# A change to a kernel

A Trainium2 kernel in raw Bass for eight cores. Each change is traced through the code before it is run; then its result is given, and at the end why.

## The inputs

From the reference program:

~~~python
D_MODEL = 1024
BATCH = 8
SEQ = 2048
DEPTH = 2
N_EVEN = (DEPTH + 1) // 2
N_ODD = DEPTH // 2
CONV_DIM = D_MODEL // 2
CONV_WIDTH = 3
HGRN_HEADS = 4
HGRN_EXPAND = 128
HGRN_HEAD_V = (D_MODEL // 2) // HGRN_HEADS
HGRN_KEY_DIM = HGRN_HEADS * HGRN_EXPAND
HGRN_VAL_DIM = HGRN_HEADS * HGRN_HEAD_V
HGRN_CHUNK = 64
EVEN_SPLITS = [CONV_DIM] * 3 + [HGRN_KEY_DIM] * 2 + [HGRN_VAL_DIM] * 2
EVEN_IN = sum(EVEN_SPLITS)
EVEN_MIX = CONV_DIM + HGRN_VAL_DIM
RET_HEADS = 4
RET_HEAD_K = D_MODEL // RET_HEADS
RET_HEAD_V = 2 * RET_HEAD_K
RET_K_DIM = RET_HEADS * RET_HEAD_K
RET_V_DIM = RET_HEADS * RET_HEAD_V
RET_CHUNK = 128
ROPE_BASE = 10000.0
ODD_SPLITS = [RET_K_DIM, RET_K_DIM, RET_V_DIM, RET_V_DIM]
ODD_IN = sum(ODD_SPLITS)
FFN_HIDDEN = -(-(8 * D_MODEL) // (3 * 256)) * 256
EPS = 1e-6
def setup_inputs(seed: int = 0) -> dict:
    key = jax.random.key(seed)
    ks = jax.random.split(key, 16)
    f32 = jnp.float32
    def dense(k, shape, fan_in):
        return jax.random.normal(k, shape, f32) * (fan_in ** -0.5)
    def gain(k, shape):
        return 1.0 + 0.02 * jax.random.normal(k, shape, f32)
    return {
        "x": jax.random.normal(ks[0], (BATCH, SEQ, D_MODEL), f32),
        "positions": jnp.broadcast_to(jnp.arange(SEQ, dtype=jnp.int32), (BATCH, SEQ)),
        "norm_mix_w": gain(ks[1], (DEPTH, D_MODEL)),
        "norm_ffn_w": gain(ks[2], (DEPTH, D_MODEL)),
        "norm_final_w": gain(ks[3], (D_MODEL,)),
        "even_w_in": dense(ks[4], (N_EVEN, D_MODEL, EVEN_IN), D_MODEL),
        "conv_w": dense(ks[5], (N_EVEN, CONV_WIDTH, CONV_DIM), CONV_WIDTH),
        "hgrn_lb_logits": 0.1 * jax.random.normal(ks[6], (N_EVEN + 1, HGRN_KEY_DIM), f32),
        "hgrn_norm_w": gain(ks[7], (N_EVEN, HGRN_VAL_DIM)),
        "even_w_out": dense(ks[8], (N_EVEN, EVEN_MIX, D_MODEL), EVEN_MIX),
        "odd_w_in": dense(ks[9], (N_ODD, D_MODEL, ODD_IN), D_MODEL),
        "ret_norm_w": gain(ks[10], (N_ODD, RET_V_DIM)),
        "odd_w_out": dense(ks[11], (N_ODD, RET_V_DIM, D_MODEL), RET_V_DIM),
        "ffn_w_in": dense(ks[12], (DEPTH, D_MODEL, 2 * FFN_HIDDEN), D_MODEL),
        "ffn_w_out": dense(ks[13], (DEPTH, FFN_HIDDEN, D_MODEL), FFN_HIDDEN),
    }
~~~

## The kernel

This version passes the check below. Parts that the changes do not touch are left out, as marked.

~~~python
import math
import numpy as np
import concourse.bass as bass
import concourse.mybir as mybir
from concourse.bass_utils import run_bass_kernel_spmd
F32 = mybir.dt.float32
BF16 = mybir.dt.bfloat16
I32 = mybir.dt.int32
AF = mybir.ActivationFunctionType
ALU = mybir.AluOpType
D = 1024
KD = 8
FF = 2816
SL = 2048
T = SL // 128
GS = 512
NG = SL // GS
TPG = GS // 128
NJ = 4 * NG
NU = 4 * NG
NT = 4 * T
NR = 4 * NG
EPS = 1e-6
TWO_PI = 2.0 * math.pi
CW1 = 6.28125
CW2 = TWO_PI - CW1
ARENA = 16144
NS = 12
NXN = 3
NOT = 3
HS, HB, LNC = 48, 52, 56
ROPE = 18
EV, F0, RT, F1, FIN = 0, 1, 2, 3, 4
def ffn_groups():
    return [[0, 1], [2, 3, 4], [5, 6, 7], [8, 9, 10]]
def weight_schedule():
    L = []
    def in_tile(tag, name, pieces):
        L.append((tag, "in", name, pieces))
    def out_tile(tag, name, r0):
        L.append((tag, "out", name, r0))
    def half_tile(tag, name, k0, c0):
        L.append((tag, "half", name, (k0, c0)))
    for cp in range(2):
        for nm in "acb":
# ... lines 46 to 54 left out
    def ffn(l):
        for grp in ffn_groups():
            for jp in grp:
                in_tile(("ffg", l, jp), ("ffn_w_in", l), [(jp * 256, 256)])
                in_tile(("ffu", l, jp), ("ffn_w_in", l), [(FF + jp * 256, 256)])
            for jp in grp:
                out_tile(("ffo", l, jp), ("ffn_w_out", l), jp * 256)
# ... lines 62 to 91 left out
class Signal:
    def __init__(self, nc, name, values):
        self.sem = nc.semaphore(name).__enter__()
        self.name = name
        self.n = 0
        self.values = values
    def mark(self, ins, *event, by=1):
        self.n += by
        ins.then_inc(self.sem, by)
        self.values[(self.name,) + event] = self.n
        return self.n
    def at(self, *event):
        return self.values.get((self.name,) + event, 1)
class Banks:
    def __init__(self, nc, values):
        self.ps = [nc.psum_tensor("pm%d" % i, [128, 512], F32).__enter__() for i in range(8)]
        self.full = [Signal(nc, "bank_full%d" % i, values) for i in range(8)]
        self.free = [Signal(nc, "bank_free%d" % i, values) for i in range(8)]
        self.where = {}
    def take(self, pe, bank, *use):
        self.where[use] = bank
        pe.wait_ge(self.free[bank], self.full[bank].n)
        return self.ps[bank]
    def fill(self, ins, *use):
        self.full[self.where[use]].mark(ins, *use)
    def release(self, ins, *use):
        ins.then_inc(self.free[self.where[use]].sem, 1)
    def of(self, *use):
        return self.ps[self.where[use]]
    def filled(self, *use):
        b = self.where[use]
        return self.full[b], self.full[b].at(*use)
    def freed(self, *use):
        b = self.where[use]
        return self.free[b], self.full[b].at(*use)
class Engine:
    def __init__(self, e):
        self.e = e
        self.past = {}
    def wait_ge(self, signal, value):
        if self.past.get(signal.name, 0) < value:
            self.e.wait_ge(signal.sem, value)
            self.past[signal.name] = value
class Norm:
    def __init__(self, p):
        self.p = p
        self.n = 0
    def step(self):
        n = self.n
        self.n += 1
        if n < T:
            yield ("ms", self.p, n)
        if 1 <= n < T + 1:
            yield ("scale", self.p, n - 1)
        if 3 <= n < T + 3:
            yield ("flip", self.p, n - 3)
    def upto(self, t):
        while self.n < t + 4:
            yield from self.step()
def program_steps():
    np0, npf, np1, npg = Norm(EV), Norm(F0), Norm(RT), Norm(F1)
    count = {"gate_up": 0, "rope": 0}
    def gate_up(l, norm, gi, li, jp, ci, g, begin=False):
        yield from norm.upto(g * TPG + TPG - 1)
        yield ("gate_up", l, gi, li * 2 + ci, jp, ci, g, count["gate_up"] % 2)
        count["gate_up"] += 1
        if begin:
            return
        if norm.n < T + 3:
            yield from norm.step()
        elif l == 0:
            yield ("rope", count["rope"])
            count["rope"] += 1
    def norm_step():
        for s in np0.step():
            yield s
            if s[0] == "scale" and s[2] >= 8:
                yield ("load", 1 if s[2] < T - 1 else 2)
    def job(name, j):
        if 0 <= j < NJ:
            yield (name, j)
    yield from np0.upto(TPG - 1)
    for u in range(NU):
        g = u % 8 // 2
        if u < 8:
            while np0.n < g * TPG + TPG + 3:
                yield from norm_step()
            yield from norm_step()
        yield ("conv", u)
        if u == 3:
            yield ("bounds",)
        if u < 7:
            yield from norm_step()
        elif u == 7:
            yield ("used", [(nm, 0) for nm in "acb"])
        elif u % 2 == 0:
            yield from job("prod", u // 2 - 5)
            yield ("proj", u // 2 - 4)
        else:
            yield ("log", u // 2 - 4)
            yield ("exp", u // 2 - 4)
    yield ("conv_end",)
    yield ("used", [(nm, 1) for nm in "acb"])
    yield ("recurrence",)
    for i in range(T + 2):
        j = i + TPG
        yield from job("prod", j - 1)
        if 1 <= i <= T:
            yield ("rec", i - 1)
        yield from job("proj", j)
        if NJ - 4 <= j < NJ:
            yield ("used", [("qf", j % 4)])
        npf_steps = list(npf.step()) if i >= 3 else []
        for s in npf_steps:
            if s[0] != "ms":
                yield s
        if 1 <= i <= T:
            yield ("y", i - 1)
        if i < T:
            yield ("gate", i)
        yield from job("log", j)
        if i < T:
            yield ("V", i)
        if i == T + 1:
            yield ("even_end",)
            for ci in range(2):
                yield from gate_up(0, npf, 0, 0, 0, ci, 0, begin=True)
        if i >= 2:
            yield ("yflip", i - 2)
# ... lines 221 to 249 left out
    def rotary(n):
        r = n + 6
        if r < 4 * NR:
            yield ("rotary", r // 4, r % 4)
            if r % 16 == 15:
                yield ("used", [("rq", r // 16), ("rk", r // 16)])
    def before_retention(t):
        yield from np1.step()
        if 8 <= t < 14:
            yield from rotary(t - 14)
    yield ("ffn", 0)
    yield from ffn(0, npf, before_retention, begun=(0,))
# ... lines 262 to 290 left out
    def final(t):
        yield ("final", t)
    yield ("ffn", 1)
    yield from ffn(1, npg, final, begun=(0,))
    yield ("final", T)
class Arena:
    def __init__(self, t, nelem):
        self.t = t
        self.off = 0
        self.top = nelem
    def reset(self, off=0):
        self.off = off
    def f(self, n):
        o = self.off
        self.off += (n + 15) // 16 * 16
        assert self.off <= self.top, (self.off, self.top)
        return self.t[:, o:o + n]
    def b(self, n):
        return self.f((n + 1) // 2).bitcast(BF16)[:, 0:n]
    def f_top(self, n):
        self.top -= (n + 15) // 16 * 16
        assert self.off <= self.top, (self.off, self.top)
        return self.t[:, self.top:self.top + n]
def emit(values):
    nc = bass.Bass("TRN2", target_bir_lowering=False, dynamic_dma_scratch_size=4096)
    dr = {}
    def din(name, shape, dt=F32):
        dr[name] = nc.dram_tensor(name, shape, dt, kind="ExternalInput").ap()
# ... lines 319 to 332 left out
    out_d = nc.dram_tensor("out", [SL, D], F32, kind="ExternalOutput").ap()
    xv = dr["x"].rearrange("(t p) d -> p t d", p=128)
    ov = out_d.rearrange("(t p) d -> p t d", p=128)
    def sbt(name, shape, dt):
        return nc.sbuf_tensor(name, shape, dt).__enter__()
# ... lines 338 to 352 left out
    nst = sbt("nst", [128, 64], F32)
    AR = Arena(sbt("arena", [128, ARENA], F32), ARENA)
    qs, th, lg, ex = (AR.f(GS) for _ in range(4))
    edge = AR.f(4 * 48).rearrange("p (h c) -> p h c", h=4)
    G = AR.f(4 * T).rearrange("p (h c) -> p h c", h=4)
# ... lines 358 to 372 left out
    for _ in range(2):
# ... lines 374 to 407 left out
    def sig(name):
        return Signal(nc, name, values)
    x_in = [sig("x_in%d" % t) for t in range(T)]
# ... lines 411 to 416 left out
    ident_ok, half_ok, mean_sq, xn_ok = sig("ident_ok"), sig("half_ok"), sig("mean_sq"), sig("xn_ok")
# ... lines 418 to 425 left out
    bk = Banks(nc, values)
    w_done = {}
    order = list(program_steps())
    def slot(tag):
        return windex[tag] % NS
    def w_at(tag):
        return w_in[slot(tag)], 16 * (windex[tag] // NS + 1)
    def w_cols(tag):
        return ring[:, slot(tag), :].rearrange("p (k c) -> p k c", k=8)
    def w_half(tag):
        return ring[:, slot(tag), :].rearrange("p (k c) -> p k c", k=4)
    def w_rows(tag):
        return ring[:, slot(tag), :].rearrange("p (r c) -> p r c", r=2)
    def h_ready(p, t):
        if p == EV:
            return x_in[t], 16
        return bk.freed(*{F0: ("mix_out", t, 1), RT: ("down", 0, 3, t, 1), F1: ("ret_out", NT - T + t, 1), FIN: ("down", 1, 3, t, 1)}[p])
    def xn_ready(p, t):
        return (xn_dve, xn_dve.at(t)) if p == EV and t < TPG else (xn_ok, xn_ok.at(p, t))
    def unit(u):
        return u // 8, u % 8 // 2, u % 2
    def tensor_program(eng):
        pe = Engine(eng)
        rot = {"pm": 0, "flip": 0, "any": 0, "rec": 0, "ret": 0}
        def bank6():
            rot["pm"] += 1
            return (rot["pm"] - 1) % 6
        def bank2():
            rot["flip"] += 1
            return 6 + (rot["flip"] - 1) % 2
        def bank8():
            rot["any"] += 1
            return (rot["any"] - 1) % 8
        def bank7():
            rot["rec"] += 1
            return (rot["rec"] - 1) % 7
        def bank_ret():
            rot["ret"] += 1
            return (0, 1, 5)[(rot["ret"] - 1) % 3]
        def project(out, lhs, rhs, use):
            n = len(lhs)
            for i in range(n):
                mm = eng.matmul(out, lhsT=lhs[i], rhs=rhs[i], start=i == 0, stop=i == n - 1)
            bk.fill(mm, *use)
        def flip(out, src, n, use):
            for k in range(n):
                tr = eng.transpose(out=out[:, k * 128:(k + 1) * 128], in_=src[:, k * 128:(k + 1) * 128], identity=ident[:])
            bk.fill(tr, *use)
        def hn_cols(g):
            return [hnT[:, k, g * GS:(g + 1) * GS] for k in range(KD)]
        def hn_rows(t):
            return [hnT[:, k, t * 128:(t + 1) * 128] for k in range(KD)]
        stage = "even"
        for s in order:
            if s[0] in ("ffn", "recurrence", "retention"):
                stage = s[0]
            elif s[0] == "flip":
                _, p, t = s
                pt = bk.take(pe, {"even": bank8, "recurrence": bank7, "ffn": bank2, "retention": lambda: 6}[stage](), "flip", p, t)
                pe.wait_ge(ident_ok, ident_ok.at())
                pe.wait_ge(*xn_ready(p, t))
                flip(pt[:, :].bitcast(BF16), xn[t % NXN][:], KD, ("flip", p, t))
            elif s[0] == "conv":
                u = s[1]
                cp, g, ci = unit(u)
                pe.wait_ge(*bk.freed("flip", EV, g * TPG + TPG - 1))
                cs = slice(ci * 128, (ci + 1) * 128)
                for nm in "acb":
                    w = w_cols((nm, cp))
                    p = bk.take(pe, bank8(), "conv", nm, u)
                    pe.wait_ge(*w_at((nm, cp)))
                    project(p[:, 0:GS], [w[:, k, cs] for k in range(KD)], hn_cols(g), ("conv", nm, u))
                    w_done[(nm, cp)] = ("conv", nm, u)
            elif s[0] == "proj":
                j = s[1]
                g, hh = j // 4, j % 4
                w = w_cols(("qf", hh))
                pe.wait_ge(*w_at(("qf", hh)))
                pq = bk.take(pe, bank8() if stage == "even" else bank7(), "q", j)
                project(pq[:, 0:GS], [w[:, k, 0:128] for k in range(KD)], hn_cols(g), ("q", j))
                pf = bk.take(pe, bank8() if stage == "even" else bank7(), "f", j)
                project(pf[:, 0:GS], [w[:, k, 128:256] for k in range(KD)], hn_cols(g), ("f", j))
                w_done[("qf", hh)] = ("f", j)
            elif s[0] in ("V", "gate"):
                nm, t = s
                tag = "hi" if nm == "V" else "hg"
                p = bk.take(pe, bank7(), nm, t)
                for i in range(2):
                    pe.wait_ge(*w_at((tag, i)))
                    w_done[(tag, i)] = (nm, t)
                project(p[:, :], hn_rows(t), [w_half((tag, k // 4))[:, k % 4, :] for k in range(KD)], (nm, t))
            elif s[0] == "scores":
                t = s[1]
                g = t // TPG
                b, lo = g % 2, (t % TPG) * 128
                q_, k_ = qt[b], kt[b]
                if t < T - 1:
                    pt = bk.take(pe, bank7(), "k_flip", t)[:, :].bitcast(BF16)
                    pe.wait_ge(kt_ok, kt_ok.at(4 * g + 3))
                    for hh in range(4):
                        tr = eng.transpose(out=pt[:, hh * 128:(hh + 1) * 128], in_=k_[:, hh, lo:lo + 128], identity=ident[:])
                    bk.fill(tr, "k_flip", t)
                pv = bk.take(pe, bank7(), "scores", t)[:, :].rearrange("p (h i) -> p h i", h=4)
                pe.wait_ge(kt_ok, kt_ok.at(4 * g + 3))
                pe.wait_ge(qt_ok, qt_ok.at(4 * g + 3))
# ... lines 531 to 534 left out
            elif s[0] == "rec":
                t = s[1]
                g = t // TPG
                b, sl = g % 2, slice((t % TPG) * 128, (t % TPG + 1) * 128)
                po = bk.take(pe, 7, "o", t)
# ... lines 540 to 563 left out
            elif s[0] == "mix_out":
                _, t, half = s
                p = bk.take(pe, bank7(), "mix_out", t, half)
                pe.wait_ge(*bk.freed("conv", "b", NU - 1))
                for i in range(4):
                    pe.wait_ge(*w_at(("eo", i)))
                    w_done[("eo", i)] = ("mix_out", t, half)
                pe.wait_ge(*bk.freed("yflip", t))
# ... lines 572 to 574 left out
            elif s[0] == "gate_up":
                _, l, gi, c, jp, ci, g, _ = s
                cs = slice(ci * 128, (ci + 1) * 128)
                pe.wait_ge(*bk.freed("flip", F0 if l == 0 else F1, g * TPG + TPG - 1))
                for nm in ("ffg", "ffu"):
                    w = w_cols((nm, l, jp))
                    p = bk.take(pe, bank6(), nm, l, gi, c, g)
                    pe.wait_ge(*w_at((nm, l, jp)))
                    project(p[:, 0:GS], [w[:, k, cs] for k in range(KD)], hn_cols(g), (nm, l, gi, c, g))
                    w_done[(nm, l, jp)] = (nm, l, gi, c, g)
            elif s[0] == "down":
# ... lines 586 to 588 left out
                for half in range(2):
                    p = bk.take(pe, bank6(), "down", l, gi, t, half)
                    for j in range(nk):
                        pe.wait_ge(*bk.freed("ffu", l, gi, j, t // TPG))
                    for jp in grp:
                        pe.wait_ge(*w_at(("ffo", l, jp)))
                        w_done[("ffo", l, jp)] = ("down", l, gi, t, half)
                    project(p[:, :], [aT[:, j, t * 128:(t + 1) * 128] for j in range(nk)],
                            [w_rows(("ffo", l, grp[j // 2]))[:, j % 2, half * 512:(half + 1) * 512] for j in range(nk)],
                            ("down", l, gi, t, half))
            elif s[0] == "rotary":
                _, G_, part = s
                hh, g = G_ // 4, G_ % 4
                tag = ("r" + "qk"[part // 2], hh)
                pe.wait_ge(*bk.freed("flip", RT, g * TPG + TPG - 1))
                p = bk.take(pe, bank6() if stage == "ffn" else bank_ret(), "rotary", G_, part)
                pe.wait_ge(*w_at(tag))
                w = w_cols(tag)[:, :, (part % 2) * 128:(part % 2 + 1) * 128]
                project(p[:, 0:GS], [w[:, k, :] for k in range(KD)], hn_cols(g), ("rotary", G_, part))
                w_done[tag] = ("rotary", G_, part)
            elif s[0] in ("ret_v", "ret_g"):
# ... lines 610 to 612 left out
                p = bk.take(pe, bank_ret(), s[0], n)
                pe.wait_ge(*bk.freed("flip", RT, t))
                for i in range(2):
                    pe.wait_ge(*w_at((nm, hh, i)))
                    w_done[(nm, hh, i)] = (s[0], n)
                project(p[:, :], hn_rows(t), [w_half((nm, hh, k // 4))[:, k % 4, :] for k in range(KD)], (s[0], n))
# ... lines 619 to 646 left out
            elif s[0] == "ret_flip":
                n = s[1]
                pt = bk.take(pe, 6, "ry_flip", n)[:, 0:256].bitcast(BF16)
                pe.wait_ge(ys_ok, ys_ok.at(n))
                flip(pt, y_sb[n % 2], 4, ("ry_flip", n))
            elif s[0] == "ret_out":
                _, n, half = s
                hh = n // T
                p = bk.take(pe, bank_ret(), "ret_out", n, half)
                pe.wait_ge(*bk.freed("ry_flip", n))
                for i in range(2):
                    pe.wait_ge(*w_at(("ro", hh, i)))
                    w_done[("ro", hh, i)] = ("ret_out", n, half)
                project(p[:, :], [yT[n % 2][:, j, :] for j in range(4)],
                        [w_rows(("ro", hh, j // 2))[:, j % 2, half * 512:(half + 1) * 512] for j in range(4)],
                        ("ret_out", n, half))
    def scalar_program(eng):
        act = Engine(eng)
        cpk_in.mark(eng.dma_start(out=cpk[:], in_=dr["c_small"]), by=16)
        ident_in.mark(eng.dma_start(out=ident_f[:], in_=dr["c_ident"]), by=16)
        def last_tap(u):
            cp, g, ci = unit(u)
            act.wait_ge(*bk.freed("conv", "c", u))
            if u >= 2:
                act.wait_ge(*bk.freed("conv", "b", u - 2))
            tap = cvw[:, 8 + 2 * cp + ci:9 + 2 * cp + ci]
            tc_ok.mark(eng.activation(out=tcv[u % 2], in_=ub[ci][g % 2][:, 2:2 + GS], func=AF.Copy, scale=tap), u)
        junk_last = (mean_sq, 0)
        sgt_last = [None, None]
        for s in order:
            if s[0] == "ms" or (s[0] == "final" and s[1] < T):
                p, t = (s[1], s[2]) if s[0] == "ms" else (FIN, s[1])
                act.wait_ge(*h_ready(p, t))
                if p > EV:
                    act.wait_ge(*xn_ready(p - 1, t))
                act.wait_ge(*junk_last)
                sq = eng.activation(out=junk[:], in_=h[:, t, :], func=AF.Square, scale=1.0, accum_out=nst[:, t:t + 1])
                junk_last = mean_sq, mean_sq.mark(sq, p, t)
            elif s[0] == "conv":
                u = s[1]
                cp, g, ci = unit(u)
                if u >= 4:
                    act.wait_ge(*bk.freed("conv", "b", u - 4))
                if g > 0:
                    act.wait_ge(*bk.freed("conv", "c", u - 2))
                    u_edge.mark(eng.activation(out=ub[ci][g % 2][:, 0:2], in_=ub[ci][1 - g % 2][:, GS:GS + 2], func=AF.Copy, scale=1.0), u)
                act.wait_ge(*bk.filled("conv", "a", u))
                cp_ = eng.activation(out=ub[ci][g % 2][:, 2:2 + GS], in_=bk.of("conv", "a", u)[:, 0:GS], func=AF.Copy, scale=1.0)
                bk.release(cp_, "conv", "a", u)
                if u > 0:
                    last_tap(u - 1)
            elif s[0] == "bounds":
                act.wait_ge(lb_dve, lb_dve.at("diff"))
                lb_act.mark(eng.activation(out=small[:, 40:44], in_=small[:, 36:40], func=AF.Sigmoid, scale=1.0), "sig")
                lb_act.mark(eng.activation(out=small[:, 44:48], in_=small[:, 36:40], func=AF.Sigmoid, scale=-1.0), "one_minus")
                act.wait_ge(lb_dve, lb_dve.at("half"))
                lb_act.mark(eng.activation(out=small[:, 56:60], in_=small[:, 48:52], func=AF.Ln, scale=1.0), "ln")
            elif s[0] == "conv_end":
                last_tap(NU - 1)
            elif s[0] == "proj":
                j = s[1]
                act.wait_ge(*bk.filled("q", j))
                if j >= 1:
                    act.wait_ge(qt_ok, qt_ok.at(j - 1))
                bk.release(eng.activation(out=qs, in_=bk.of("q", j)[:, 0:GS], func=AF.Silu, scale=1.0), "q", j)
                act.wait_ge(*bk.filled("f", j))
                if j >= 1:
                    act.wait_ge(kt_ok, kt_ok.at(j - 1))
                bk.release(eng.activation(out=th, in_=bk.of("f", j)[:, 0:GS], func=AF.Tanh, scale=0.5), "f", j)
            elif s[0] == "log":
                j = s[1]
# ... lines 718 to 720 left out
                act.wait_ge(*bk.freed("f", j))
                ln = eng.activation(out=lg, in_=th, func=AF.Ln, scale=small[:, HS + hh:HS + hh + 1], bias=small[:, HB + hh:HB + hh + 1])
                lg_ok.mark(ln, j)
            elif s[0] == "exp":
                j = s[1]
                g, hh = j // 4, j % 4
                act.wait_ge(ex_ok, ex_ok.at(j))
                act.wait_ge(act_step, act_step.mark(eng.activation(out=lg, in_=ex, func=AF.Exp, scale=-1.0)))
                up = eng.activation(out=ex, in_=ex, func=AF.Exp, scale=1.0, bias=small[:, LNC + hh:LNC + hh + 1])
                exp_ok.mark(up, j)
                g1 = G[:, hh, 4 * g:4 * g + 4]
                act.wait_ge(gsum_ok, gsum_ok.at(j))
                gexp_ok.mark(eng.activation(out=g1, in_=g1, func=AF.Exp, scale=1.0), j)
            elif s[0] == "V":
                t = s[1]
                act.wait_ge(*bk.filled("V", t))
                if t == 0:
                    act.wait_ge(*bk.freed("conv", "b", NU - 1))
                bk.release(eng.activation(out=V_c[t % 2], in_=bk.of("V", t)[:, :], func=AF.Copy, scale=1.0), "V", t)
            elif s[0] == "gate":
# ... lines 741 to 759 left out
            elif s[0] == "gate_up":
# ... lines 761 to 766 left out
                sgt_last[i2] = ("ffu", l, gi, c, g)
            elif s[0] == "rope" and s[1] < 4 * ROPE and s[1] % ROPE in (11, 17):
                n = s[1]
                cb = n // ROPE
                act.wait_ge(rope_dve, rope_dve.at(n - 1))
                to = (sinT if n % ROPE == 11 else cosT)[:, cb * 512:(cb + 1) * 512]
                rope_sin.mark(eng.activation(out=to, in_=xn[0][:].bitcast(F32), func=AF.Sin, scale=1.0), n)
            elif s[0] == "ret_v":
                n = s[1]
                act.wait_ge(*bk.filled("ret_v", n))
                bk.release(eng.activation(out=V_sb[n % 2], in_=bk.of("ret_v", n)[:, :], func=AF.Copy, scale=1.0), "ret_v", n)
            elif s[0] == "ret_flip":
                n = s[1]
                act.wait_ge(*bk.filled("ry_flip", n))
                pt = bk.of("ry_flip", n)[:, 0:256].bitcast(BF16)
                cp = eng.activation(out=yT[n % 2], in_=pt.rearrange("p (j c) -> p j c", j=4), func=AF.Copy, scale=1.0)
                bk.release(cp, "ry_flip", n)
            elif s[0] == "ret_norm":
                n = s[1]
                bn = bnst[n % 2]
                act.wait_ge(*bk.filled("r_o", n))
                act.wait_ge(rstd_ok, rstd_ok.at(n))
                if n > 0:
                    act.wait_ge(ys_ok, ys_ok.at(n - 1))
                yy = eng.activation(out=y1, in_=bk.of("r_o", n)[:, :], func=AF.Identity, scale=bn[:, 11:12], bias=bn[:, 12:13])
                bk.release(yy, "r_o", n)
            elif s[0] == "ret_g":
                n = s[1]
                act.wait_ge(*bk.filled("ret_g", n))
                if n >= 2:
                    act.wait_ge(ys_ok, ys_ok.at(n - 2))
                bk.release(eng.activation(out=gsb[n % 2], in_=bk.of("ret_g", n)[:, :], func=AF.Silu, scale=1.0), "ret_g", n)
    def vector_program(eng):
        dve = Engine(eng)
        def h_add(t, half, *use):
            dve.wait_ge(*bk.filled(*use))
            hs = h[:, t, half * 512:(half + 1) * 512]
            bk.release(eng.tensor_tensor(out=hs, in0=bk.of(*use)[:, :], in1=hs, op=ALU.add), *use)
        dve.wait_ge(ident_in, 16)
        ident_ok.mark(eng.tensor_copy(out=ident[:], in_=ident_f[:]))
        dve.wait_ge(cpk_in, 16)
        lb_dve.mark(eng.tensor_tensor(out=small[:, 36:40], in0=lbl[:, 0:4], in1=lbl[:, 4:8], op=ALU.subtract), "diff")
        half_ok.mark(eng.memset(nst[:, 62:63], -0.5))
        dve_step.mark(eng.memset(edge[:, :, 0:1], 0.0))
        for ci in range(2):
            dve_step.mark(eng.memset(ub[ci][0][:, 0:2], 0.0), "ub")
        def other_taps(u):
            cp, g, ci = unit(u)
            cc = 2 * cp + ci
            src, tc_ = ub[ci][g % 2], tcv[u % 2]
            dve.wait_ge(tc_ok, tc_ok.at(u))
            if g > 0:
                dve.wait_ge(u_edge, u_edge.at(u))
            dve_step.mark(eng.scalar_tensor_tensor(out=tc_, in0=src[:, 1:1 + GS], scalar=cvw[:, 4 + cc:5 + cc], in1=tc_, op0=ALU.mult, op1=ALU.add))
            dve.wait_ge(dve_step, dve_step.n)
            dve_step.mark(eng.scalar_tensor_tensor(out=tc_, in0=src[:, 0:GS], scalar=cvw[:, cc:cc + 1], in1=tc_, op0=ALU.mult, op1=ALU.add))
            dve.wait_ge(dve_step, dve_step.n)
            dve.wait_ge(*bk.filled("conv", "b", u))
            mx = eng.tensor_tensor(out=mixc[:, cc, g * GS:(g + 1) * GS], in0=bk.of("conv", "b", u)[:, 0:GS], in1=tc_, op=ALU.mult)
            bk.release(mx, "conv", "b", u)
        for s in order:
            if s[0] == "flip":
                _, p, t = s
                dve.wait_ge(*bk.filled("flip", p, t))
                pt = bk.of("flip", p, t)[:, :].bitcast(BF16).rearrange("p (k c) -> p k c", k=KD)
                to = eng.tensor_tensor(out=hnT[:, :, t * 128:(t + 1) * 128], in0=pt, in1=nw[p].unsqueeze(2).to_broadcast([128, KD, 128]),
                                       op=ALU.mult)
                bk.release(to, "flip", p, t)
            elif s[0] == "scale" and s[1] == EV and s[2] < TPG:
                _, p, t = s
                dve.wait_ge(root_ok, root_ok.at(t))
                if t >= NXN:
                    dve.wait_ge(*bk.filled("flip", p, t - NXN))
                xn_dve.mark(eng.tensor_scalar(out=xn[t % NXN][:], in0=h[:, t, :], scalar1=nst[:, 32 + t:33 + t], scalar2=None, op0=ALU.mult), t)
            elif s[0] == "conv":
                u = s[1]
                cp, g, ci = unit(u)
                src = ub[ci][g % 2]
                if cp == 1 and g == 0:
                    dve.wait_ge(*bk.freed("conv", "b", u - 4))
                    dve_step.mark(eng.memset(src[:, 0:2], 0.0))
                dve.wait_ge(*bk.filled("conv", "c", u))
                dve.wait_ge(*bk.freed("conv", "a", u))
                uc = eng.tensor_tensor(out=src[:, 2:2 + GS], in0=bk.of("conv", "c", u)[:, 0:GS], in1=src[:, 2:2 + GS], op=ALU.mult)
                bk.release(uc, "conv", "c", u)
                if cp == 1 and g == 0:
                    dve.wait_ge(dve_step, dve_step.n)
                if u > 0:
                    other_taps(u - 1)
            elif s[0] == "bounds":
                dve.wait_ge(lb_act, lb_act.at("one_minus"))
                lb_dve.mark(eng.tensor_scalar(out=small[:, 48:52], in0=small[:, 44:48], scalar1=0.5, scalar2=None, op0=ALU.mult), "half")
                dve.wait_ge(lb_dve, lb_dve.at("half"))
                lb_dve.mark(eng.tensor_tensor(out=small[:, 52:56], in0=small[:, 40:44], in1=small[:, 48:52], op=ALU.add), "bias")
            elif s[0] == "conv_end":
                other_taps(NU - 1)
            elif s[0] == "log":
                j = s[1]
                g, hh = j // 4, j % 4
                dve.wait_ge(smask_in, 16)
                dve.wait_ge(lg_ok, lg_ok.at(j))
                if j >= 1:
                    dve.wait_ge(qt_ok, qt_ok.at(j - 1))
                dve_step.mark(eng.tensor_tensor_scan(out=ex, data0=smask[:, 0:GS], data1=lg, initial=0.0, op0=ALU.mult, op1=ALU.add))
                dve.wait_ge(dve_step, dve_step.n)
                edge_ok.mark(eng.tensor_copy(out=edge[:, hh, 8 * g + 1:8 * g + 9], in_=ex.rearrange("p (c j) -> p c j", j=64)[:, :, 63]), j)
                e2 = edge[:, hh, 8 * g:8 * g + 8].rearrange("p (c two) -> p c two", two=2)
# ... lines 874 to 882 left out
            elif s[0] == "recurrence":
                dve.wait_ge(*bk.freed("conv", "b", NU - 1))
                for i in range(2):
                    zero_ok.mark(eng.memset(sTc[i][64:128, :, 0:64], 0.0))
# ... lines 887 to 899 left out
            elif s[0] == "rec" and s[1] < T - 1:
                t = s[1]
                pk = bk.of("kv", t)
                dve.wait_ge(*bk.filled("kv", t))
                dve.wait_ge(gexp_ok, gexp_ok.at(4 * (t // TPG) + 3))
                if t > 0:
                    dve.wait_ge(st_ok, st_ok.at(t))
# ... lines 907 to 977 left out
            elif s[0] == "rotary":
# ... lines 979 to 985 left out
                if part % 2 == 0:
                    if G_ > 0 or part > 0:
                        dve.wait_ge(rot_ok, rot_ok.at(G_ if part else G_ - 1, 0 if part else 1, 1))
                    eng.tensor_tensor(out=tt[0], in0=p[:, :], in1=cosT[:, al], op=ALU.mult)
                    bk.release(eng.tensor_tensor(out=tt[2], in0=p[:, :], in1=sinT[:, al], op=ALU.mult), "rotary", G_, part)
# ... lines 991 to 1004 left out
            elif s[0] == "ret_mix":
# ... lines 1006 to 1017 left out
                if t < T - 1:
                    for a in range(2):
                        dve.wait_ge(*bk.filled("r_kv", n, a))
                        pkv = bk.of("r_kv", n, a)
                        if t == 0:
                            if hh > 0:
                                dve.wait_ge(stb_ok, stb_ok.at(n - 2))
                            up = eng.tensor_copy(out=Ur[:, a, :], in_=pkv[:, :])
                        else:
                            dve.wait_ge(*bk.freed("r_kv", n - 1, a))
                            dve.wait_ge(stb_ok, stb_ok.at(n - 1))
                            up = eng.scalar_tensor_tensor(out=Ur[:, a, :], in0=Ur[:, a, :], scalar=gC, in1=pkv[:, :], op0=ALU.mult, op1=ALU.add)
                        bk.release(up, "r_kv", n, a)
            elif s[0] == "ret_out":
# ... lines 1032 to 1034 left out
                h_add(n % T, half, "ret_out", n, half)
            elif s[0] == "final" and s[1] >= 1:
                u = s[1] - 1
                dve.wait_ge(fw_in, 16)
                dve.wait_ge(rs_ok, rs_ok.at(u))
                if u >= NOT:
                    dve.wait_ge(out_done[u % NOT], 16 * (u // NOT))
                ot_ok.mark(eng.scalar_tensor_tensor(out=ot[u % NOT], in0=h[:, u, :], scalar=nst[:, 32 + u:33 + u], in1=fw, op0=ALU.mult, op1=ALU.mult), u)
    def pool_program(eng):
        pool = Engine(eng)
        issued, used = 0, set()
        def load_weights(issued, limit):
            while issued < limit and (issued < NS or issued - NS in used):
                if issued >= NS:
                    pool.wait_ge(*bk.filled(*w_done[wlist[issued - NS][0]]))
                w_in[issued % NS].mark(eng.dma_start(out=ring[:, issued % NS, :], in_=dr["wtiles"][issued]), by=16)
                issued += 1
            return issued
        def root(p, t):
            pool.wait_ge(half_ok, half_ok.at())
            pool.wait_ge(mean_sq, mean_sq.at(p, t))
            pool_step.mark(eng.tensor_scalar(out=nst[:, 16 + t:17 + t], in0=nst[:, t:t + 1], scalar1=1.0 / D, scalar2=EPS, op0=ALU.mult, op1=ALU.add))
            pool.wait_ge(pool_step, pool_step.n)
            return eng.tensor_tensor(out=nst[:, 32 + t:33 + t], in0=nst[:, 16 + t:17 + t], in1=nst[:, 62:63], op=ALU.pow)
        issued = load_weights(issued, 3)
        for s in order:
            if s[0] == "load":
                issued = load_weights(issued, issued + s[1])
            elif s[0] == "used":
                used |= {windex[tag] for tag in s[1]}
                issued = load_weights(issued, len(wlist))
            elif s[0] == "scale" and s[1] == EV and s[2] < TPG:
                root_ok.mark(root(EV, s[2]), s[2])
            elif s[0] == "scale":
                _, p, t = s
                pool_step.mark(root(p, t))
                pool.wait_ge(pool_step, pool_step.n)
                if t >= NXN:
                    pool.wait_ge(*bk.filled("flip", p, t - NXN))
                elif p > EV:
                    pool.wait_ge(*bk.filled("flip", p - 1, T - NXN + (t - T) % NXN))
                if p == RT and t < 2:
                    pool.wait_ge(rope_sin, rope_sin.at(4 * ROPE - 1))
                xn_ok.mark(eng.tensor_scalar(out=xn[t % NXN][:], in0=h[:, t, :], scalar1=nst[:, 32 + t:33 + t], scalar2=1.0, op0=ALU.mult, op1=ALU.mult), p, t)
            elif s[0] == "final" and s[1] >= 1:
                rs_ok.mark(root(FIN, s[1] - 1), s[1] - 1)
            elif s[0] == "log":
# ... lines 1082 to 1084 left out
                mid = edge[:, hh, 8 * g + 1:8 * g + 9].rearrange("p (c two) -> p c two", two=2)[:, :, 0:1]
                pool.wait_ge(edge_ok, edge_ok.at(j))
                ex_ok.mark(eng.tensor_tensor(out=first, in0=first, in1=mid.to_broadcast([128, TPG, 64]), op=ALU.subtract), j)
            elif s[0] == "prod":
                j = s[1]
                g, hh = j // 4, j % 4
                if g >= 2:
                    pool.wait_ge(*bk.filled("o", 4 * g - 5))
                pool.wait_ge(exp_ok, exp_ok.at(j))
                qt_ok.mark(eng.tensor_tensor(out=qt[g % 2][:, hh, :], in0=qs, in1=ex, op=ALU.mult), j)
            elif s[0] == "recurrence":
                pool.wait_ge(gwn_in, 16)
                gwn_ok.mark(eng.tensor_scalar(out=gwn, in0=gwn, scalar1=-1.0, scalar2=1.0, op0=ALU.mult, op1=ALU.mult))
            elif s[0] == "gate":
                t = s[1]
                pool.wait_ge(gwn_ok, gwn_ok.at())
                pool.wait_ge(*bk.freed("gate", t))
                gate_ok.mark(eng.tensor_tensor(out=gate[t % 2], in0=gate[t % 2], in1=gwn, op=ALU.mult), t)
            elif s[0] == "rec":
                t = s[1]
                hs = hst[t % 2]
                pool.wait_ge(head_sq, head_sq.at(t, 3))
                pool_step.mark(eng.tensor_scalar(out=hs[:, 4:8], in0=hs[:, 0:4], scalar1=1.0 / 128, scalar2=EPS, op0=ALU.mult, op1=ALU.add))
                pool.wait_ge(pool_step, pool_step.n)
                head_rs.mark(eng.tensor_tensor(out=hs[:, 8:12], in0=hs[:, 4:8], in1=nst[:, 62:63].to_broadcast([128, 4]), op=ALU.pow), t)
                if t < T - 1:
                    n = t + 1
                    pool.wait_ge(*bk.freed("kv", t))
                    pool.wait_ge(gexp_ok, gexp_ok.at(4 * (n // TPG) + 3))
                    st_ok.mark(eng.tensor_tensor(out=st4[n % 2], in0=U4[:, :, :], in1=G[:, :, n:n + 1].to_broadcast([128, 4, 128]), op=ALU.mult), n)
            elif s[0] == "rotary" and s[2] % 2 == 1:
                _, G_, part = s
                dst = (qT if part == 1 else kT)[G_ % 3]
                if G_ >= 3:
                    pool.wait_ge(*bk.filled("r_o", 4 * G_ - 9))
                pool.wait_ge(rot_in, rot_in.at(G_, part // 2))
                rot_ok.mark(eng.tensor_tensor(out=dst[:, 0, :], in0=tt[0], in1=tt[1], op=ALU.subtract), G_, part // 2, 0)
                pool.wait_ge(*bk.freed("rotary", G_, part))
                rot_ok.mark(eng.tensor_tensor(out=dst[:, 1, :], in0=tt[2], in1=tt[3], op=ALU.add), G_, part // 2, 1)
            elif s[0] == "ret_mix":
# ... lines 1125 to 1127 left out
                bn = bnst[n % 2]
                pool.wait_ge(var_ok, var_ok.at(n))
                pool_step.mark(eng.tensor_tensor(out=bn[:, 11:12], in0=bn[:, 10:11], in1=nst[:, 62:63], op=ALU.pow))
                pool.wait_ge(pool_step, pool_step.n)
                rstd_ok.mark(eng.tensor_scalar(out=bn[:, 12:13], in0=bn[:, 8:9], scalar1=bn[:, 11:12], scalar2=-1.0, op0=ALU.mult, op1=ALU.mult), n)
                if t < T - 1:
                    pool.wait_ge(*bk.freed("r_kv", n, 1))
                    stb_ok.mark(eng.tensor_scalar(out=stb[n % 2], in0=Ur[:, :, :], scalar1=gC, scalar2=1.0, op0=ALU.mult, op1=ALU.mult), n)
            elif s[0] == "ret_norm":
                n = s[1]
                pool.wait_ge(*bk.freed("r_o", n))
                pool.wait_ge(gs_ok, gs_ok.at(n))
                if n >= 2:
                    pool.wait_ge(*bk.filled("ry_flip", n - 2))
                ys_ok.mark(eng.tensor_tensor(out=y_sb[n % 2], in0=y1, in1=gsb[n % 2], op=ALU.mult), n)
            elif s[0] == "ret_g":
                n = s[1]
                pool.wait_ge(rnw_in[n // T % 2], 16 * (n // T // 2 + 1))
                pool.wait_ge(*bk.freed("ret_g", n))
                gs_ok.mark(eng.tensor_tensor(out=gsb[n % 2], in0=gsb[n % 2], in1=rnw[n // T % 2], op=ALU.mult), n)
    def sync_program(eng):
        sp = Engine(eng)
        for t in range(T):
            x_in[t].mark(eng.dma_start(out=h[:, t, :], in_=xv[:, t, :]), by=16)
        cmask_in.mark(eng.dma_start(out=cmask[:], in_=dr["c_mask"]), by=16)
        smask_in.mark(eng.dma_start(out=smask[:], in_=dr["c_smask"]), by=16)
        gwn_in.mark(eng.dma_start(out=gwn, in_=dr["hgrn_norm_w"].partition_broadcast(128)), by=16)
        for cb in range(4):
            if cb == 0:
                sp.wait_ge(*bk.freed("flip", F0, T - 1))
            else:
                sp.wait_ge(rope_sin, rope_sin.at(cb * ROPE - 1))
            pos_in.mark(eng.dma_start(out=xn[1][:].bitcast(I32), in_=dr["positions"][:, cb * 512:(cb + 1) * 512].partition_broadcast(128)), by=16)
        rmask_in.mark(eng.dma_start(out=smask[:], in_=dr["c_rmask"]), by=16)
        rvec_in.mark(eng.dma_start(out=rvec[:, 0:12], in_=dr["c_rvec"]), by=16)
        for hh in range(4):
            if hh == 1:
                sp.wait_ge(*bk.freed("down", 0, 3, T - 1, 1))
            elif hh > 1:
                sp.wait_ge(gs_ok, gs_ok.at((hh - 1) * T - 1))
            rnw_in[hh % 2].mark(eng.dma_start(out=rnw[hh % 2], in_=dr["ret_norm_w"][:, hh * 512:(hh + 1) * 512].partition_broadcast(128)), by=16)
        sp.wait_ge(*bk.freed("rotary", NR - 1, 3))
        fw_in.mark(eng.dma_start(out=fw, in_=dr["norm_final_w"].partition_broadcast(128)), by=16)
        for t in range(T):
            sp.wait_ge(ot_ok, ot_ok.at(t))
            out_done[t % NOT].mark(eng.dma_start(out=ov[:, t, :], in_=ot[t % NOT]), by=16)
        for i in range(NOT):
            sp.wait_ge(out_done[i], out_done[i].n)
    with nc.Block() as block:
        block.tensor(tensor_program)
# ... lines 1178 to 1182 left out
def build_program():
    values = {}
    emit(values)
    return emit(values)
# ... lines 1187 to 1205 left out
def small_pack(inputs):
    f = lambda a: np.asarray(a, np.float32)
    res = np.zeros((128, 64), np.float32)
    res[:, 0:16] = f(inputs["norm_mix_w"]).reshape(2, KD, 128).transpose(2, 0, 1).reshape(128, 16)
    res[:, 16:32] = f(inputs["norm_ffn_w"]).reshape(2, KD, 128).transpose(2, 0, 1).reshape(128, 16)
    res[:, 32:44] = f(inputs["conv_w"])[0].reshape(3, 4, 128).transpose(2, 0, 1).reshape(128, 12)
    res[:, 44:52] = f(inputs["hgrn_lb_logits"]).reshape(2, 4, 128).transpose(2, 0, 1).reshape(128, 8)
    res[:, 52] = (10000.0 ** (-np.arange(128, dtype=np.float64) / 128)).astype(np.float32)
    return res
# ... lines 1215 to 1233 left out
_CACHE = {}
def kernel(**inputs):
    x = np.asarray(inputs["x"])
    B, SL, _ = x.shape
    if SL not in _CACHE:
        _CACHE[SL] = build_program()
    nc = _CACHE[SL]
    maps = make_in_maps(inputs, B, SL)
    res = run_bass_kernel_spmd(nc, maps, core_ids=list(range(B)))
    return np.stack([np.asarray(r["out"]) for r in res.results], axis=0).astype(np.float32)
~~~

## The check

Each version is built for the chip and then run in the instruction-level simulator with its race detector on. The run must end, and the outputs must be finite and agree with the reference within bounds. A version can fail by a data race, a semaphore race, a deadlock, NaN or inf, wrong values, a read of memory that it has not written, or a refusal by the build. The simulator fills memory that was never written with NaN and refuses most reads of bytes that still belong to an earlier tile.

## Change 1, to the kernel above

~~~diff
--- before.py
+++ after.py
@@ -133,23 +133,24 @@
             self.e.wait_ge(signal.sem, value)
             self.past[signal.name] = value
 class Norm:
-    def __init__(self, p):
+    def __init__(self, p, scale_lag=1, flip_lag=3):
         self.p = p
         self.n = 0
+        self.scale_lag, self.flip_lag = scale_lag, flip_lag
     def step(self):
         n = self.n
         self.n += 1
         if n < T:
             yield ("ms", self.p, n)
-        if 1 <= n < T + 1:
-            yield ("scale", self.p, n - 1)
-        if 3 <= n < T + 3:
-            yield ("flip", self.p, n - 3)
+        if 0 <= n - self.scale_lag < T:
+            yield ("scale", self.p, n - self.scale_lag)
+        if 0 <= n - self.flip_lag < T:
+            yield ("flip", self.p, n - self.flip_lag)
     def upto(self, t):
-        while self.n < t + 4:
+        while self.n < t + self.flip_lag + 1:
             yield from self.step()
 def program_steps():
-    np0, npf, np1, npg = Norm(EV), Norm(F0), Norm(RT), Norm(F1)
+    np0, npf, np1, npg = Norm(EV, 0, 1), Norm(F0), Norm(RT), Norm(F1)
     count = {"gate_up": 0, "rope": 0}
     def gate_up(l, norm, gi, li, jp, ci, g, begin=False):
         yield from norm.upto(g * TPG + TPG - 1)
@@ -173,21 +174,21 @@
     yield from np0.upto(TPG - 1)
     for u in range(NU):
         g = u % 8 // 2
-        if u < 8:
-            while np0.n < g * TPG + TPG + 3:
-                yield from norm_step()
+        if 2 <= u < 6:
+            yield from norm_step()
             yield from norm_step()
         yield ("conv", u)
         if u == 3:
             yield ("bounds",)
-        if u < 7:
-            yield from norm_step()
+        if u < 2:
+            for _ in range(2 * u + 1):
+                yield from norm_step()
         elif u == 7:
             yield ("used", [(nm, 0) for nm in "acb"])
-        elif u % 2 == 0:
+        elif u >= 8 and u % 2 == 0:
             yield from job("prod", u // 2 - 5)
             yield ("proj", u // 2 - 4)
-        else:
+        elif u >= 8:
             yield ("log", u // 2 - 4)
             yield ("exp", u // 2 - 4)
     yield ("conv_end",)
@@ -489,13 +490,14 @@
                 u = s[1]
                 cp, g, ci = unit(u)
                 pe.wait_ge(*bk.freed("flip", EV, g * TPG + TPG - 1))
-                cs = slice(ci * 128, (ci + 1) * 128)
                 for nm in "acb":
                     w = w_cols((nm, cp))
-                    p = bk.take(pe, bank8(), "conv", nm, u)
-                    pe.wait_ge(*w_at((nm, cp)))
-                    project(p[:, 0:GS], [w[:, k, cs] for k in range(KD)], hn_cols(g), ("conv", nm, u))
-                    w_done[(nm, cp)] = ("conv", nm, u)
+                    for v in {0: (0, 1), 1: ()}.get(u, (u,)):
+                        cs = slice((v % 2) * 128, (v % 2 + 1) * 128)
+                        p = bk.take(pe, bank8(), "conv", nm, v)
+                        pe.wait_ge(*w_at((nm, cp)))
+                        project(p[:, 0:GS], [w[:, k, cs] for k in range(KD)], hn_cols(g), ("conv", nm, v))
+                        w_done[(nm, cp)] = ("conv", nm, v)
             elif s[0] == "proj":
                 j = s[1]
                 g, hh = j // 4, j % 4
@@ -802,11 +804,11 @@
             dve.wait_ge(*bk.filled(*use))
             hs = h[:, t, half * 512:(half + 1) * 512]
             bk.release(eng.tensor_tensor(out=hs, in0=bk.of(*use)[:, :], in1=hs, op=ALU.add), *use)
+        half_ok.mark(eng.memset(nst[:, 62:63], -0.5))
         dve.wait_ge(ident_in, 16)
         ident_ok.mark(eng.tensor_copy(out=ident[:], in_=ident_f[:]))
         dve.wait_ge(cpk_in, 16)
         lb_dve.mark(eng.tensor_tensor(out=small[:, 36:40], in0=lbl[:, 0:4], in1=lbl[:, 4:8], op=ALU.subtract), "diff")
-        half_ok.mark(eng.memset(nst[:, 62:63], -0.5))
         dve_step.mark(eng.memset(edge[:, :, 0:1], 0.0))
         for ci in range(2):
             dve_step.mark(eng.memset(ub[ci][0][:, 0:2], 0.0), "ub")
@@ -1056,6 +1058,7 @@
             pool_step.mark(eng.tensor_scalar(out=nst[:, 16 + t:17 + t], in0=nst[:, t:t + 1], scalar1=1.0 / D, scalar2=EPS, op0=ALU.mult, op1=ALU.add))
             pool.wait_ge(pool_step, pool_step.n)
             return eng.tensor_tensor(out=nst[:, 32 + t:33 + t], in0=nst[:, 16 + t:17 + t], in1=nst[:, 62:63], op=ALU.pow)
+        pool.wait_ge(x_in[1], 16)
         issued = load_weights(issued, 3)
         for s in order:
             if s[0] == "load":
@@ -1148,6 +1151,8 @@
     def sync_program(eng):
         sp = Engine(eng)
         for t in range(T):
+            if t == TPG:
+                sp.wait_ge(*w_at(("a", 0)))
             x_in[t].mark(eng.dma_start(out=h[:, t, :], in_=xv[:, t, :]), by=16)
         cmask_in.mark(eng.dma_start(out=cmask[:], in_=dr["c_mask"]), by=16)
         smask_in.mark(eng.dma_start(out=smask[:], in_=dr["c_smask"]), by=16)
~~~

### Trace

1. The diff in order.
 - `Norm` gets `scale_lag` and `flip_lag`; `np0` becomes `Norm(EV, 0, 1)`, the others keep 1 and 3.
 - The conv loop of `program_steps` places norm steps differently: two before u = 2..5, one after u = 0, three after u = 1. The proj/log branches get explicit `u >= 8`.
 - The tensor engine's conv does units 0 and 1 together at u = 0 and nothing at u = 1, which alters the `bank8()` rotation.
 - `half_ok`'s memset moves to the front of the vector program.
 - Pool waits `x_in[1]` before its first three weight loads.
 - SP waits `w_at(("a", 0))` before loading x tile 4.

2. Are all norm steps still emitted? `np0.upto(3)` runs while n < 3 + 1 + 1 = 5, so n = 0..4 gives ms 0..4, scale 0..4 and flips 0..3. After conv 0, n = 5 gives flip 4. After conv 1, n = 6, 7, 8 gives flips 5, 6, 7. Before conv 2, n = 9, 10 gives flips 8, 9. Before u = 3, 4, 5 come flips 10/11, 12/13, 14/15; the last is n = 16. Conv 2 needs flip 7, conv 4 flip 11 and conv 6 flip 15, all earlier in the order. Every tile is covered once.

3. Weight loads: scale 8..14 gives one load each and scale 15 gives two, so 7 + 2 + 3 = 12 = `NS`. All of these scales come through `norm_step`, since `upto` reaches only scale 4. No slot is overwritten here.

4. Can the new DMA waits form a cycle? SP issues x tiles 0..3, then waits for slot 0's load (16). Pool issues that load after `x_in[1]` reaches 16, and SP issued tile 1 before its own wait. Each of these semaphores has its full count from one DMA at that point. The chain has no back edge.

5. `half_ok`: Pool's `root` still waits `half_ok` before reading `nst[:, 62:63]`, and the memset now depends on nothing. This closes.

6. Scale lag 0 and the xn slots: scale 3 on the vector engine waits `bk.filled("flip", p, t - NXN)`, that is flip 0, which precedes it in the tensor order. Scale 4 on Pool writes `xn[1]` after flip 1 is filled. Flip 1 was itself made after `xn_dve.at(1)`, so the write by the other engine is also ordered. `ms` precedes `scale` in the same step; Pool waits `mean_sq.at(p, t)`. Reuse of `xn` closes.

7. The bank rotation has changed, so the takes are listed. In stage "even" flips and convs all draw from `bank8()`, the take index mod 8:
 - indices 0..3: flips 0..3, banks 0..3;
 - conv at u = 0, `for nm in "acb"` outside and v in (0, 1) inside: a0 = 4, a1 = 5, c0 = 6, c1 = 7, b0 = 8 (bank 0), b1 = 9 (bank 1);
 - flip 4 = 10 (bank 2);
 - conv at u = 1: `{0: (0, 1), 1: ()}` yields nothing;
 - flips 5, 6, 7 = 11, 12, 13 (banks 3, 4, 5);
 - flips 8, 9 = 14, 15 (banks 6, 7);
 - conv at u = 2: a2 = 16 (bank 0), c2 = 17 (bank 1), b2 = 18 (bank 2).

8. Who frees each reused bank?
 - b0 and b1 need flips 0 and 1 released; the vector engine does that before its conv 0.
 - Flip 4 needs flip 2 freed, and flip 5 needs flip 3 freed; both are early.
 - Flip 6 on bank 4 needs a0, released by the scalar engine's conv 0. Flip 7 on bank 5 needs a1, released in its conv 1; both need only filled banks.
 - Flip 8 on bank 6 needs c0, released in the vector engine's conv 0. Flip 9 on bank 7 needs c1, released in its conv 1.
 - a2 on bank 0 needs b0. It is released by `other_taps(0)`, which runs at the vector engine's conv 1. That needs `tc_ok.at(0)`, marked by `last_tap(0)` in the scalar engine's conv 1 after a1. All are available.

9. c2 on bank 1 needs b1 freed. `take` issues `pe.wait_ge(self.free[bank], self.full[bank].n)`; `full[1]` was marked by flip 1 (1) and b1 (2), so the wait is `free[1] >= 2`. Flip 1's release gives 1. The second comes only from `bk.release(mx, "conv", "b", u)` in `other_taps(1)`.
 Where does `other_taps(1)` run? In the vector program's conv branch, `if u > 0: other_taps(u - 1)`, so at u = 2. That branch first does `dve.wait_ge(*bk.filled("conv", "c", u))` with u = 2, then the multiply, and only then the taps.

10. So the question is whether anything lets c2 fill before b1 is released. The vector engine's order is conv 1 (with taps 0), flips 5 to 9, then conv 2, and it holds at `full[1] >= 3`. That third mark is c2's last matmul. The tensor engine runs in program order and holds at `free[1] >= 2` before that matmul. Neither `past` cache helps: the tensor engine's earlier wait on `free[1]` was for 1 (taking b1), and the vector engine's on `full[1]` was for flip 1's value 1. The scalar engine cannot help: `last_tap(1)` gives `tc_ok`, not `free[1]`. The two waits are mutual on every schedule.

11. Check against the version before. There flips 0..4 are 0..4, a0, c0, b0 = 5, 6, 7, flips 5, 6 = 8, 9, a1, c1, b1 = 10, 11, 12, flips 7, 8 = 13, 14, a2 = 15, c2 = 16 (bank 0). c2 waits on flip 5, released before conv 1, and b1's bank 4 is next taken at index 20, after conv 2's three takes. The deferred taps did no harm; bringing b1 forward by pairing units put its bank exactly eight takes before c2.

12. Other places briefly. ub edges, `tcv[u % 2]` and the scalar conv waits are keyed by unit, and the unit tags are unchanged, so their waits still name real events. Unit 1's matmuls read hnT columns of g = 0, covered by the wait on flip 3. The edit of `proj`/`log` to `u >= 8` emits the same pairs as before. No new operand form appears. The lines left out of `program_steps` lie after this region, and the vector conv branch is printed whole.

13. Ranking: one fault, certain on any timing: tensor engine waiting for bank 1 to take c2, vector engine waiting for c2 before freeing bank 1. It arises in the first quarter of the conv phase, before any output. The forecast is a deadlock.

Verdict before the run: it deadlocks (chance of passing: 3 in 100).

### Result

The version deadlocked.

~~~text
DeadlockException: Deadlock detected!
simulate(): machine quiescent with 5 timeline(s) still parked — deadlock:
  Core 0: PE waits for ACT, ACT waits for PE.
  Core 0: PE is stuck at I-206 (EventSemaphore, just before kernel.py:469): bank_free1 (Sem189) is 1 and must be >= 2. ACT I-11296 (Activation, kernel.py:717) would add 1, but comes 152 instructions after I-11144, where ACT is stuck; 238 more instructions would add to it.
  Core 0: ACT is stuck at I-11144 (EventSemaphore, just before kernel.py:696): bank_full5 (Sem185) is 2 and must be >= 3. PE I-251 (Matmult, kernel.py:469) would add 1, but comes 45 instructions after I-206, where PE is stuck; 235 more instructions would add to it.
  Core 0: SP is stuck at I-18630 (EventSemaphore, just before kernel.py:1165): bank_free7 (Sem195) is 2 and must be >= 27. DVE I-13241 (TensorTensor, kernel.py:827) would add 1, but comes 42 instructions after I-13199, where DVE is stuck; 96 more instructions would add to it.
  Core 0: PL is stuck at I-16905 (EventSemaphore, just before kernel.py:1058): mean_sq (Sem147) is 13 and must be >= 14. ACT I-11156 (Activation, kernel.py:685) would add 1, but comes 12 instructions after I-11144, where ACT is stuck; 66 more instructions would add to it.
  Core 0: DVE is stuck at I-13199 (EventSemaphore, just before kernel.py:852): bank_full1 (Sem181) is 2 and must be >= 3. PE I-214 (Matmult, kernel.py:469) would add 1, but comes 8 instructions after I-206, where PE is stuck; 237 more instructions would add to it.
~~~

## Trying a fix

Steps 9 and 10 found it: PE holds at `bank_free1` 1 of 2 to take c2, DVE at `bank_full1` 2 of 3 before `other_taps(1)` frees b1. ACT already waits for a3, so tap 1 is done; the taps must precede DVE's wait for c.

~~~diff
--- before.py
+++ after.py
@@ -848,4 +848,6 @@
                     dve.wait_ge(*bk.freed("conv", "b", u - 4))
                     dve_step.mark(eng.memset(src[:, 0:2], 0.0))
+                if u > 0:
+                    other_taps(u - 1)
                 dve.wait_ge(*bk.filled("conv", "c", u))
                 dve.wait_ge(*bk.freed("conv", "a", u))
@@ -854,6 +856,4 @@
                 if cp == 1 and g == 0:
                     dve.wait_ge(dve_step, dve_step.n)
-                if u > 0:
-                    other_taps(u - 1)
             elif s[0] == "bounds":
                 dve.wait_ge(lb_act, lb_act.at("one_minus"))
~~~

`tc_ok.at(1)` needs only a2 on bank 0, freed by b0, so b1 is released before c2 needs bank 1. One demand is that a of unit u never waits for b of unit u - 1 or c of unit u; the rotation up to the repeating pattern shows no such wait. Taps and multiply touch different `ub` buffers, and the memset wait stays. A race behind the deadlock is the remaining risk, judged small. Chance of passing: 88 in 100.

The patched version passed the check.

The run confirms that freeing b1 before awaiting c2 removes the deadlock, with no race behind it; the patched version was not run on a chip. The patch cures the fault. It moves the taps of every unit but the last, whose taps stay at `conv_end`, though the cycle was at u = 2, so each multiply after unit 0, and its release of c, now follows the previous taps. The "must" is too strong: another bank order for b1 or c2 would also do. "needs only a2" is false: `last_tap(1)` also waits for c1 to be freed.

## Why change 1 failed

The rule comes from the code: `take` holds the tensor engine until the bank's previous user is released, so that release may not sit, on its own engine, behind a wait, direct or through another engine, for the new fill or for anything else that the tensor engine issues after the take. Before the change, b1's bank was next taken by a3, after the deferred taps.

A chip would likely hang too: the Trainium skill's page on debugging hangs lists unsatisfiable waits as a cause.

The trace in hindsight. Steps 9 and 10 decided it, and the result settles that the scalar engine passed conv 2, as step 10 implied. The message's "PE waits for ACT" names a later ACT release that would also add to `bank_free1`; the release of b1 itself is the vector engine's, in `other_taps(1)`, behind the wait on `bank_full1` where DVE is stuck.

Step 11's comparison holds on a recount. In the earlier kernel `np0.upto(TPG - 1)` runs n = 0..6 and gives flips 0..3, and the one `norm_step` before conv 0 gives flip 4, which yields the indices that the step lists.

Step 4's "slot 0's load" rests on the partly left-out weight schedule. The patched version keeps the new DMA waits, the norm lags and the paired units as the change made them, and it passed.

To carry over. When a change reorders takes from a rotating set of PSUM banks, recount the take indices and check, for each reuse, that the previous user's release does not sit, on its engine, behind a wait, direct or through another engine, for the new fill or for anything else that the tensor engine issues after the take.
